# A change to a kernel

A Trainium2 kernel in raw Bass. Each change is traced through the code before it is run; then its result is given, and at the end why.

## The inputs

From the reference program:

~~~python
D_MODEL = 1024
BATCH = 1
SEQ = 512
DEPTH = 2
HEAD_DIM = 64
N_HEADS_A = 8
N_HEADS_B = 8
N_KV_HEADS_B = 2
DILATED_BRANCHES = ((128, 1), (512, 4), (2048, 16))
WINDOW_B = 128
REL_BUCKETS = 32
REL_MAX_DIST = 1024
N_REL_HEADS = N_HEADS_A + N_HEADS_B
D_ATTN_IN = (3 * N_HEADS_A + N_HEADS_B + 2 * N_KV_HEADS_B) * HEAD_DIM
D_ATTN_OUT = (N_HEADS_A + N_HEADS_B) * HEAD_DIM
RWKV_HEAD = 64
RWKV_HEADS = D_MODEL // RWKV_HEAD
DECAY_LORA = 64
AAA_LORA = 64
GATE_LORA = 128
D_FF = 4 * D_MODEL
N_ATTN_LAYERS = (DEPTH + 1) // 2
N_RWKV_LAYERS = DEPTH // 2
NORM_EPS = 1e-6
GN_EPS = 64e-5
NEG_INF = -1e30
F32 = jnp.float32
DEPTH_2 = 1
PLE_DIM = 256
S5_WIDTH = 512
S5_GROUP = 16
S5_GROUPS = S5_WIDTH // S5_GROUP
S5_STATE = 64
S5_DT_MIN = 1e-3
S5_DT_MAX = 1e-1
LRU_WIDTH = 1280
LRU_HEADS = 10
LRU_HEAD_DIM = LRU_WIDTH // LRU_HEADS
LRU_C = 8.0
CONV_WIDTH = 4
IN_COLS = 2 * S5_WIDTH + 2 * LRU_WIDTH + 2 * D_MODEL
_drawn_inputs = setup_inputs
def setup_inputs(seed=0):
    out = dict(first_inputs(seed))
    for name, value in second_inputs(seed + 1).items():
        if name != "x":
            out[name + "_2"] = value
    return out
def setup_inputs(seed=0):
    import zlib
    import numpy as np
    out = dict(_drawn_inputs(seed))
    spreads = {}
    factors = {'attn_sink': 8.0,
     'rk_gn_b': 4.613,
     'rk_w1': 5.709,
     'rk_w2': 6.013,
     's5_a_re_2': 64.0,
     's5_a_im_2': 37.576,
     's5_log_dt_2': 45.056,
     's5_b_re_2': 52.864,
     's5_b_im_2': 54.632,
     's5_c_re_2': 52.768,
     's5_c_im_2': 51.952,
     'conv_b_2': 5.697,
     'lru_b_a_2': 44.761,
     'lru_b_x_2': 8.0,
     'g_post_2': 2.849}
    for name, (base, spread) in spreads.items():
        noise = np.random.default_rng([zlib.crc32(name.encode()), seed]).standard_normal(out[name].shape)
        drawn = base * np.exp(spread * noise) if base else spread * noise
        out[name] = __import__('jax').numpy.asarray(drawn.astype(out[name].dtype))
    for name, factor in factors.items():
        out[name] = (out[name] * factor).astype(out[name].dtype)
    return out
~~~

## The kernel

This version passes the check below. Parts that the changes do not touch are left out, as marked.

~~~python
from contextlib import ExitStack
import numpy as np
import concourse.bass as bass
from concourse import mybir
P = 128
SEQ = 512
D = 1024
DT = D // P
FF = 4 * D
FT = FF // P
HEAD = 64
NORM_EPS = 1e-6
GN_EPS = 64e-5
NEG = -1e30
ARENA = 30800
# ... lines 16 to 24 left out
XT = S5W // P
LRUW = 1280
LT = LRUW // P
CONV = 4
# ... lines 29 to 36 left out
SINK_AT = 4
PAD = SEQ + 2
LPAD = SEQ + CONV - 1
F32 = mybir.dt.float32
F32R = mybir.dt.float32r
ALU = mybir.AluOpType
ACT = mybir.ActivationFunctionType
AX = mybir.AxisListType
DENSE = [
    ("qk", 13, DT), ("v", 5, DT), ("attn_out", DT, DT),
    ("up0a", FT // 2, DT), ("down0a", DT, FT // 2), ("up0b", FT // 2, DT), ("down0b", DT, FT // 2),
    ("r", DT, DT), ("lora_w", 1, DT), ("k", DT, DT), ("lora_a", 1, DT), ("lora_g", 2, DT), ("rv", DT, DT), ("o", DT, DT),
# ... lines 49 to 55 stand in the diff
    for name, n, k in DENSE:
        first_block[name], first_tile[name] = len(last_tile), tile
        units = n * k
        for b in range(-(-units // UPB)):
            last = min(units, (b + 1) * UPB) - 1
            last_tile.append(tile + last // k + 1)
            split += name in SPLIT
            split_count.append(split)
        tile += n
    return first_block, first_tile, last_tile, split_count
FIRST_BLOCK, FIRST_TILE, LAST_TILE, SPLIT_COUNT = plan()
SHAPE = {name: (n, k) for name, n, k in DENSE}
NBLOCKS = len(LAST_TILE)
IN_TILES = ([("s5x", x) for x in range(XT)] + [("lrux", x) for x in range(LT)] + [("gs", x) for x in range(DT)]
            + [("gl", x) for x in range(DT)] + [("s5g", x) for x in range(XT)] + [("lrug", x) for x in range(LT)])
IN_COLUMN = {"s5x": 0, "s5g": XT, "lrux": 2 * XT, "lrug": 2 * XT + LT, "gs": 2 * XT + 2 * LT, "gl": 2 * XT + 2 * LT + DT}
# ... lines 72 to 77 left out
GATED = 2 * DT + XT + LT
# ... lines 79 to 85 left out
for _name, _n in [("norm_g", 8 * DT), ("mu_prev", 6 * DT), ("mu_next", 6 * DT), ("k_k", DT), ("k_a", DT),
                  ("r_k", DT), ("gn_w", DT), ("gn_b", DT), ("w0", 2 * DT), ("a0", 2 * DT), ("g_pre", DT),
                  ("g_post", DT), ("a_re", ST), ("a_im", ST), ("log_dt", ST), ("s5_d", XT),
                  ("conv_w", CONV * LT), ("conv_b", LT), ("b_a", LT), ("b_x", LT), ("lam", LT),
# ... lines 90 to 141 left out
def program(nc, t, out):
    ctx = ExitStack()
    with ctx:
# ... lines 145 to 147 left out
        def sem(name):
            if name not in sems:
                sems[name] = ctx.enter_context(nc.semaphore(name))
            return sems[name]
        def rounded(name, buf, width, first=0, dtype=F32R):
            return nc.alloc_sbuf_tensor_at(name, [P, width], dtype, offset=nc.lookup_mloc(buf).addr + 4 * first)
        ring = sb("ring", RING * BLOCK)
        ring_lo = rounded("ring_lo", ring, RING * BLOCK)
# ... lines 156 to 158 left out
        u_lo = rounded("u_lo", u, DT * PAD)
# ... lines 160 to 164 left out
        der = sb("der", 6 * DT + DT + 8 * ST + 2 * LT)
        s5c = sb("s5c", ST * 2 * 32)
        arena = sb("arena", ARENA)
# ... lines 168 to 170 left out
        top = [0]
        def take(width):
            a = arena[:, top[0]:top[0] + width]
            top[0] += width
            assert top[0] <= ARENA, top[0]
            return a
        def take_rounded(name, width):
            take(width)
            return rounded(name, arena, width, top[0] - width)
        def take_parts(name, width):
            value, low = take(width), rounded(name + "_lo", arena, width, top[0] - width)
            return value, low, take_rounded(name + "_hi", width)
        def bank(b, width=SEQ):
            return ps[:, b * SEQ:b * SEQ + width]
        def tile(buf, i):
            return buf[:, bass.ts(i, SEQ)]
# ... lines 187 to 206 left out
        SP4, SP8 = 56 + 8 * ST, 56 + 8 * ST + LT
        def derived(at, n=1):
            return der[:, at:at + n]
        wbuf = take(DT * SEQ)
        stage0 = top[0]
        qT = take(DT * SEQ)
        kT = take(5 * SEQ)
        vtok = take(4 * 640)
        attnT = take(DT * SEQ)
        bias = [take(SINK_W) for _ in range(4)]
        s_sb = [take(SINK_AT + SEQ) for _ in range(4)]
        p_sb = [take(SINK_AT + SEQ) for _ in range(4)]
# ... lines 219 to 223 left out
        attnT_lo = rounded("attnT_lo", arena, DT * SEQ, bias0 - DT * SEQ)
        attnT_hi = rounded("attnT_hi", arena, DT * SEQ, top[0] - DT * SEQ)
        s5_in = arena[:, bias0:bias0 + ST * 64]
        s5_t = [arena[:, bias0 + ST * (64 + 32 * n):bias0 + ST * (96 + 32 * n)] for n in range(2)]
        tmp0 = bias0 + ST * 128
        top[0] = stage0
        mid, mid_lo, mid_hi = take_parts("mid", FT // 2 * SEQ)
        mlp_u_hi = take_rounded("mlp_u_hi", DT * SEQ)
        relu = [take(SEQ) for _ in range(2)]
        turn_a, turn_b = [take(SEQ) for _ in range(2)], [take(SEQ) for _ in range(2)]
        turn_cs = [take(2 * SEQ) for _ in range(2)]
        top[0] = stage0
        rT = wbuf
        kk = take(DT * SEQ)
        kTr = take(DT * SEQ)
        vTr = take(DT * SEQ)
        lo_w, lo_a = take(SEQ), take(SEQ)
        lo_g = [take(SEQ) for _ in range(2)]
        lora2 = take(6 * P)
        pair0 = top[0]
        mixb = [take(DT * SEQ) for _ in range(2)]
        top[0] = pair0
        ring_hi_values = rounded("ring_hi_values", ring_hi, RING * BLOCK, dtype=F32)
        of_u, of_ring, of_ring_hi = [[b[:, n * SEQ:(n + 1) * SEQ] for n in range(RING * BLOCK // SEQ)]
                                     for b in (u, ring, ring_hi_values)]
        over_mixes = [take(SEQ) for _ in range(2 * DT)]
        beside = [take(SEQ) for _ in range((ARENA - top[0]) // SEQ - 1)] + [rstd[:, :]]
# ... lines 251 to 260 left out
        o_sb, dev = beside[2:4], beside[4:6]
        st_p = [take(CH) for _ in range(2)]
        p_end = [[take(NCH) for _ in range(2)] for _ in range(2)]
        def over_pairs(body):
            def of_pair(i):
                return (lambda per, c=0: i * per + c) if 0 <= i < DT else None
            for i in range(DT):
                body(i % 2, of_pair(i), of_pair(i - 1), of_pair(i + 1))
        def pair_tile(buf, n):
            return buf[:, bass.ds(n(SEQ), SEQ)]
        def pair_col(name, n, d=0):
            return cols[:, bass.ds(n(1, COLS[name] + d * DT), 1)]
# ... lines 273 to 282 stand in the diff
        def s5_pair(j, part):
            at = s5_at + (j % 4 * 4 + 2 * part) * SEQ
            return arena[:, at:at + 2 * SEQ]
        table_at = s5_at + 16 * SEQ
        s5_table = [arena[:, table_at + n * 2 * SEQ:table_at + (n + 1) * 2 * SEQ] for n in range(2)]
        s5b = sq
        sgt = free0[0:2]
        conv = [lrux[:, x * LPAD + CONV - 1:(x + 1) * LPAD] for x in range(LT)]
        conv_sum = free0[6:8]
        lru_a = [u[:, n * SEQ:(n + 1) * SEQ] for n in range(DT)] + free0[6:8]
        rate = [tile(wbuf, n) for n in range(DT)] + [sq[:, n * SEQ:(n + 1) * SEQ] for n in range(2)]
        i_t, fb = free0[2:4], free0[4:6]
        pT = s5g[:, 0:2 * SEQ]
# ... lines 296 to 310 left out
        def tmp(n):
            return arena[:, tmp0 + n * ST:tmp0 + (n + 1) * ST]
        y_ready, y_taken = sem("y_ready"), sem("y_taken")
# ... lines 314 to 316 left out
        def _(sp):
# ... lines 318 to 353 left out
            stream(RING, FIRST_BLOCK["attn_out"] - 1)
# ... lines 355 to 363 left out
            stream(FIRST_BLOCK["attn_out"] - 1, FIRST_BLOCK["attn_out"] + RING)
# ... lines 365 to 368 left out
            stream(FIRST_BLOCK["attn_out"] + RING, FIRST_BLOCK["r"] + RING)
# ... lines 370 to 372 left out
            sp.wait_ge(y_ready, FIRST_TILE["r"])
            load_lora2(0)
            stream(FIRST_BLOCK["r"] + RING, FIRST_BLOCK["o"])
# ... lines 376 to 379 left out
            b0, t0 = FIRST_BLOCK["w_in"], FIRST_TILE["w_in"]
            stream(FIRST_BLOCK["o"], b0 + RING)
# ... lines 382 to 391 left out
            for n in range(RING, len(IN_TILES)):
# ... lines 393 to 395 left out
                sp.wait_ge(y_ready, LAST_TILE[b0 + n - RING])
                slot = (b0 + n) % RING
                sp.dma_start(ring[:, slot * BLOCK:(slot + 1) * BLOCK], t["wall"][b0 + n]).then_inc(landed[slot], 16)
            assert loads == ST
            stream(FIRST_BLOCK["lru"], NBLOCKS)
        @block.tensor
        def _(pe):
            def dense(name, rhs, steps=1, rhs_ready=None, after=None, lead=None, midway=None):
                n, k = SHAPE[name]
                per = n // steps
                b0, t0 = FIRST_BLOCK[name], FIRST_TILE[name]
                def product(i, j, x):
                    unit = j * k + x
                    b = b0 + unit // UPB
                    if unit % UPB == 0 or x == 0:
                        if name in SPLIT:
# ... lines 412 to 419 left out
                    if name in SPLIT:
# ... lines 421 to 426 left out
                def bank_free(i, j):
                    if t0 + j >= 2:
                        pe.wait_ge(y_taken, i * per + (t0 + j - 1))
                def step(i):
                    first = 0
                    if lead is not None:
                        first = LEAD
                        for x in range(k):
                            lead(x)
# ... lines 436 to 441 left out
                    for j in range(first, per):
                        bank_free(i, j)
                        for x in range(k):
                            if midway is not None and x == k // 2:
                                midway(j)
# ... lines 447 to 462 left out
            def tile_before(n):
                return lambda j: mean_square(n, j - 1) if j else None
# ... lines 465 to 479 left out
            dense("qk", lambda x: (tile(attn_u_hi, x), u_lo_tile(x)), lead=split_tile(0))
# ... lines 481 to 515 left out
            pe.wait_ge(y_taken, FIRST_TILE["qk"] + DT + 1)
            scores(0)
            t0, b0 = FIRST_TILE["v"], FIRST_BLOCK["qk"]
            for j in range(5):
                pe.wait_ge(y_taken, t0 + j - 1)
                first = SHAPE["qk"][0] * DT + j * DT
                b = b0 + first // UPB
# ... lines 523 to 534 left out
            pe.wait_ge(y_taken, FIRST_TILE["attn_out"])
# ... lines 536 to 545 left out
            dense("attn_out", lambda x: (tile(attnT_hi, x), tile(attnT_lo, x)),
                  rhs_ready=lambda j, x: pe.wait_ge(sem("attn_split"), 2 * (x % 4) + x // 4 + 1) if j == 0 else None,
                  midway=tile_before(1))
            mean_square(1, DT - 1)
            def mlp(n, first_norm):
                def up(part, **kw):
                    dense(f"up{n}{part}", lambda x: (tile(mlp_u_hi, x), u_lo_tile(x)), **kw)
                def down(half, **kw):
                    dense(f"down{n}{'ab'[half]}", lambda x: (tile(mid_hi, x), tile(mid_lo, x)), rhs_ready=lambda j, x: (
                        pe.wait_ge(sem("mid_split"), FT * n + FT // 2 * half + x + 1) if j == 0 else None), **kw)
                up("a", lead=split_tile(n + 1, first_norm))
                down(0, steps=4)
                up("b", steps=2)
                down(1, midway=tile_before(first_norm + 1))
# ... lines 560 to 590 left out
            for m, (name, _) in enumerate(MIXES):
# ... lines 592 to 598 left out
                if name in ("r", "k", "lora_g"):
                    dense(name, lambda x: tile(mixb[m % 2], x), lead=mix_ready)
                else:
                    dense(name, lambda x: tile(mixb[m % 2], x), rhs_ready=mix_once)
            pe.wait_ge(y_taken, FIRST_TILE["o"])
# ... lines 604 to 646 left out
            def pair(parity, n, prev, nxt):
                F = feats[parity]
# ... lines 649 to 651 left out
                    each_crossed(A[d], F[d]["be"], F[d]["al"]).then_inc(sem("scores_ready"), 1)
# ... lines 653 to 682 left out
                        each_half(B[d], R[d]["TT"], R[d]["X"], l, 1 - d).then_inc(sem("dt_ready"), 1)
# ... lines 684 to 776 left out
            dense("o", lambda x: tile(rT, x), lead=last_outputs, midway=tiles_before)
# ... lines 778 to 781 left out
            def s5_in(p):
# ... lines 783 to 786 left out
                pe.wait_ge(y_taken, FIRST_TILE["w_in"] + p // 2 + 1)
# ... lines 788 to 813 left out
            dense("w_in", lambda x: (tile(in_u_hi, x), u_lo_tile(x)), lead=split_tile(3), after=s5_slot)
            t0, b0 = FIRST_TILE["lru"], FIRST_BLOCK["lru"]
            for n in range(2 * LT):
                pe.wait_ge(y_taken, t0 + n - 1)
                if n % UPB == 0:
                    b = b0 + n // UPB
                    pe.wait_ge(landed[b % RING], 16 * (b // RING + 1))
                at = ((b0 + n // UPB) % RING) * BLOCK + n % UPB * P
                pe.wait_ge(sem("conv_ready"), n // 2 + 1)
                nc.tensor.matmul(bank((t0 + n) % 2), ring[:, at:at + P], conv[n // 2], start=True, stop=True
                                 ).then_inc(y_ready, 1)
# ... lines 825 to 840 stand in the diff
                if n % 2 == 0 and x >= 2:
                    act.wait_ge(sem("sq_used"), DT * n + x - 1)
                nc.scalar.activation(square_tile(n, x), src, ACT.Square).then_inc(sem("sq_ready"), 1)
            def split_high(b, i=0, step=0):
                slot = slice(b % RING * BLOCK, (b % RING + 1) * BLOCK)
                act.wait_ge(landed[b % RING], i * (16 * step // RING) + 16 * (b // RING + 1))
                nc.scalar.activation(ring_hi[:, slot], ring[:, slot], ACT.Copy).then_inc(sem("weights_high"), 1)
            def split_u_high(n, u_hi):
                for x in range(DT):
                    act.wait_ge(sem("normed"), normed_before(n) + x + 1)
                    nc.scalar.activation(tile(u_hi, x), u_tile(x), ACT.Copy).then_inc(sem("u_high"), 1)
# ... lines 852 to 858 left out
            def pre_norm(n):
                for x in range(DT):
                    if n == 0:
                        act.wait_ge(sem("x_loaded"), 16)
                    else:
                        act.wait_ge(sem("h_ready"), (n // 2 - 1) * DT + x + 1)
                    if n in FOLDED:
                        g = col("norm_g", n * DT + x)
                        nc.scalar.activation(tile(mlp_u_hi, x), tile(h, x), ACT.Copy, scale=g).then_inc(sem("u_high"), 1)
# ... lines 868 to 870 left out
            def take_out(name, n, dst=wbuf, splits=0, splits_next=False):
                for x in range(DT):
                    if splits_next and x >= DT - AHEAD:
                        split_high(FIRST_BLOCK[name] + x + AHEAD)
                    if splits and x + AHEAD < DT + splits:
                        split_high(FIRST_BLOCK[name] + x + AHEAD)
                    act.wait_ge(y_ready, FIRST_TILE[name] + x + 1)
                    squares(n, x, bank((FIRST_TILE[name] + x) % 2))
                    nc.scalar.activation(tile(dst, x), bank((FIRST_TILE[name] + x) % 2), ACT.Copy).then_inc(y_taken, 1)
                    if x == DT - 2:
                        load_root()
                root_mean(n)
            def take_tile(name, x, dst, func=ACT.Copy, **kw):
                act.wait_ge(y_ready, FIRST_TILE[name] + x + 1)
                nc.scalar.activation(dst, bank((FIRST_TILE[name] + x) % 2), func, **kw).then_inc(y_taken, 1)
# ... lines 886 to 891 left out
            for x in range(3, DT):
                squares(0, x, tile(h, x))
                if x < 3 + AHEAD + 1:
                    split_high(x - 3)
# ... lines 896 to 902 left out
            nc.scalar.activation(tmp(10)[:, 0:LT], tmp(9)[:, 0:LT], ACT.Exp, scale=-1.0).then_inc(sem("lam_exp"), 1)
            nc.scalar.activation(tmp(1), derived(TH_, ST), ACT.Sin).then_inc(sem("s5_exp"), 1)
            nc.scalar.activation(tmp(2), derived(TH_, ST), ACT.Sin, scale=0.5).then_inc(sem("s5_exp"), 1)
            for x in range(DT):
                if x:
                    split_high(x + AHEAD)
# ... lines 909 to 911 left out
                act.wait_ge(y_ready, FIRST_TILE["qk"] + x + 1)
                nc.scalar.activation(by_block(tile(qT, x))[:, :, ::-1], by_block(bank((FIRST_TILE["qk"] + x) % 2)), ACT.Copy,
                                     scale=float(HEAD) ** -0.5).then_inc(y_taken, 1)
            for x in range(5):
                split_high(DT + x + AHEAD)
                take_tile("qk", DT + x, tile(kT, x))
            for x in range(5):
                split_high(DT + 5 + x + AHEAD)
# ... lines 920 to 934 left out
            def turned(n):
# ... lines 936 to 938 left out
                nc.scalar.activation(pt_sb[n % 4][:, 0:key_width(n)], bank(4 + n % 2, key_width(n)), ACT.Copy
                                     ).then_inc(sem("pt_taken"), 1)
            def output_high(idx):
                act.wait_ge(sem("o_ready"), 4 * (idx + 1))
                nc.scalar.activation(by_block(tile(attnT_hi, idx // 2 + idx % 2 * 4)), head_output(idx), ACT.Copy
# ... lines 944 to 953 left out
            take_out("attn_out", 1, splits=AHEAD)
            def turn_table(j):
# ... lines 956 to 965 left out
                nc.scalar.activation(c, c, ACT.Copy, scale=-2.0, bias=1.0).then_inc(sem("table_step"), 1)
                act.wait_ge(sem("table_step"), 4 * j + 4)
                act.dma_start(tables_dram[j], cs).then_inc(sem(f"table_stored_{j % 2}"), 16)
            def mlp(n, first_norm):
                split_high(FIRST_BLOCK[f"up{n}a"] + AHEAD)
                pre_norm(first_norm)
                def positive(j, i=0):
                    t0 = FIRST_TILE[f"up{n}{'ab'[j // (FT // 2)]}"] + j % (FT // 2)
                    act.wait_ge(y_ready, i * 8 + (t0 + 1))
                    act.wait_ge(y_taken, i * 8 + (t0 - 1))
                    nc.scalar.activation(relu[j % 2], bank(t0 % 2), ACT.Relu).then_inc(sem("relu_ready"), 1)
                def mid_high(j, i=0):
                    act.wait_ge(sem("mid_ready"), i * 8 + (n * FT + j + 1))
                    at = bass.ds(i * (8 * SEQ) + j % (FT // 2) * SEQ, SEQ)
                    nc.scalar.activation(mid_hi[:, at], mid[:, at], ACT.Copy).then_inc(sem("mid_high"), 1)
                for half, part in enumerate("ab"):
                    b0 = FIRST_BLOCK[f"up{n}{part}"]
                    if half == 0:
                        for j in range(LEAD):
                            positive(j)
                        for j in range(FT // 2):
                            if j:
                                split_high(b0 + j + AHEAD)
# ... lines 989 to 991 left out
                    else:
                        with act.Fori(0, 2) as i:
                            for j in range(8):
                                split_high(b0 + j + AHEAD, i, 8)
                                positive(FT // 2 + j, i)
                                mid_high(FT // 2 + j, i)
                    t0, b0 = FIRST_TILE[f"down{n}{part}"], FIRST_BLOCK[f"down{n}{part}"]
                    for x in range(DT):
                        for b in range(b0 + 2 * x + AHEAD, b0 + 2 * x + 2 + AHEAD):
                            if half == 0 or n == 1 or b < b0 + 2 * DT:
                                split_high(b)
                        if half == 0:
                            act.wait_ge(y_ready, t0 + x + 1)
                            nc.scalar.activation(tile(wbuf, x), bank((t0 + x) % 2), ACT.Copy).then_inc(y_taken, 1)
# ... lines 1006 to 1008 left out
                        else:
                            act.wait_ge(y_taken, t0 + x + 1)
# ... lines 1011 to 1017 left out
            def mix_starts(m):
                name, c = MIXES[m]
                if m >= 2:
                    before = MIXES[m - 2][0]
                    act.wait_ge(y_ready, FIRST_TILE[before] + SHAPE[before][0])
                for x in range(DT):
# ... lines 1024 to 1026 left out
                    nc.scalar.activation(tile(mixb[m % 2], x), u_tile(x), ACT.Copy, scale=der[:, at:at + 1]
# ... lines 1028 to 1036 left out
            def feature(n, F, step, d, b=3):
                act.wait_ge(sem("z_ready"), n(6, 2 * step + d + 1))
                z = bank(4 * d + b)
                if step == 0:
                    nc.scalar.activation(F[d]["al"], z, ACT.Sigmoid, bias=pair_col("w0", n, d)
                                         ).then_inc(sem("z_taken"), 1)
                elif step == 1:
                    nc.scalar.activation(F[d]["be"], z, ACT.Sigmoid, bias=pair_col("a0", n, d)
                                         ).then_inc(sem("z_taken"), 1)
                else:
                    nc.scalar.activation(F[d]["g"], z, ACT.Copy).then_inc(sem("z_taken"), 1)
# ... lines 1048 to 1071 left out
            act.wait_ge(y_taken, FIRST_TILE["lora_g"])
            kk_square(0)
            kk_square(1)
            for x in range(2):
                take_tile("lora_g", x, lo_g[x], ACT.Sigmoid)
# ... lines 1077 to 1103 left out
            def taken(dst, src, name):
                nc.scalar.activation(dst, src, ACT.Copy).then_inc(sem(name), 1)
# ... lines 1106 to 1114 left out
            def pair(parity, n, prev, nxt):
                F, G = feats[parity], feats[1 - parity]
# ... lines 1117 to 1119 left out
                for l in range(1, LEVELS):
# ... lines 1121 to 1123 left out
                    if nxt and l <= 2:
                        features(nxt, G, l - 1, 0)
# ... lines 1126 to 1134 left out
                    if l == 5:
                        act.wait_ge(sem("scores_ready"), n(11, 11))
                        for e in range(2):
                            ins = nc.scalar.activation(of_head(v_u[e], e), of_head(bank(3), e), ACT.Copy)
                        ins.then_inc(sem("v_turned"), 1)
                    if nxt and l in (3, 4):
                        decays(nxt, G, l - 3)
                for j in range(NCH):
# ... lines 1143 to 1145 left out
                    for d in range(2):
                        c = j if d == 0 else NCH - 1 - j
                        act.wait_ge(sem("u_ready"), n(16, 2 * j + d + 1))
                        nc.scalar.activation(v_u[1][0:HEAD, c * CH:(c + 1) * CH], bank(4 * d, 2 * CH)[0:HEAD, CH:2 * CH], ACT.Copy
                                             ).then_inc(sem("u_taken_too"), 1)
                    if nxt and j in (5, 6):
                        if prev:
                            act.wait_ge(sem("dir_gated"), prev(2, 2))
                        feature(nxt, G, 2, j - 5, 1)
# ... lines 1155 to 1165 left out
            take_out("o", 5, kTr, splits_next=True)
            mlp(1, 6)
            split_high(FIRST_BLOCK["w_in"] + AHEAD)
            pre_norm(8)
            split_u_high(8, in_u_hi)
            t0 = FIRST_TILE["w_in"]
            for n, (name, x) in enumerate(IN_TILES):
                if 0 < n < len(IN_TILES) - AHEAD:
                    split_high(FIRST_BLOCK["w_in"] + n + AHEAD)
                act.wait_ge(y_ready, t0 + n + 1)
                src = bank((t0 + n) % 2)
                if name == "s5x":
                    nc.scalar.activation(tile(s5x, x), src, ACT.Copy).then_inc(y_taken, 1)
                elif name == "lrux":
                    nc.scalar.activation(lrux[:, x * LPAD + CONV - 1:(x + 1) * LPAD], src, ACT.Copy).then_inc(y_taken, 1)
                elif name in ("gs", "gl"):
                    nc.scalar.activation(tile(gs if name == "gs" else gl, x), src, ACT.Sigmoid).then_inc(y_taken, 1)
                else:
                    k = n - XT - LT - 2 * DT
                    if k == 0:
                        act.wait_ge(sem("s5_out"), S5_PAIRS)
                    if k >= 2:
                        act.wait_ge(y_taken, t0 + n - 1)
                    nc.scalar.activation(sgt[k % 2], src, ACT.Sigmoid).then_inc(sem("silu_sigmoid"), 1)
# ... lines 1190 to 1193 left out
            t0 = FIRST_TILE["lru"]
            act.wait_ge(y_taken, t0)
            act.wait_ge(sem("gelu_ready"), XT)
            for x in range(LT):
                act.wait_ge(y_ready, t0 + 2 * x + 1)
                nc.scalar.activation(rate[x], bank((t0 + 2 * x) % 2), ACT.Sigmoid, bias=col("b_a", x)).then_inc(y_taken, 1)
                act.wait_ge(y_ready, t0 + 2 * x + 2)
                if x >= 2:
                    act.wait_ge(sem("lru_in"), x - 1)
                nc.scalar.activation(i_t[x % 2], bank((t0 + 2 * x + 1) % 2), ACT.Sigmoid, bias=col("b_x", x)).then_inc(y_taken, 1)
            def decay_rates(first, end):
                for x in range(first, end):
                    act.wait_ge(y_taken, t0 + 2 * x + 1)
                    nc.scalar.activation(lru_a[x], rate[x], ACT.Exp, scale=der[:, SP8 + x:SP8 + x + 1]).then_inc(sem("a_ready"), 1)
                    act.wait_ge(sem("a_ready"), x + 1)
                    nc.scalar.activation(rate[x], rate[x], ACT.Tanh, scale=der[:, SP4 + x:SP4 + x + 1]).then_inc(sem("tanh_ready"), 1)
# ... lines 1210 to 1218 stand in the diff
            glu_gate(1)
            decay_rates(7, LT)
            glu_gate(2)
            glu_gate(3)
            for x in range(LT):
                act.wait_ge(sem("tanh_ready"), x + 1)
# ... lines 1225 to 1234 stand in the diff
                nc.scalar.activation(sgt[x % 2], bank((FIRST_TILE["gate"] + x) % 2), ACT.Sigmoid).then_inc(y_taken, 1)
            for x in range(DT):
                act.wait_ge(sem("final"), x + 1)
                act.dma_start(out[:, x * SEQ:(x + 1) * SEQ], tile(gl, x)).then_inc(sem("out_stored"), 16)
            act.wait_ge(sem("out_stored"), 16 * DT)
        @block.vector
        def _(dve):
            V_ = nc.vector
            steps = [0]
            def mark(ins):
                steps[0] += 1
# ... lines 1246 to 1256 left out
            def pre_norm(n, g, split=None, u_hi=None):
                inverse_root(n)
                for x in range(DT + 2):
                    if x < DT:
                        scaled(g, x, tile(h, x), u_tile(x))
                    if split is not None and x >= 2:
                        dve.wait_ge(sem("u_high"), split * DT + x - 1)
                        V_.tensor_tensor(u_lo_tile(x - 2), u_tile(x - 2), tile(u_hi, x - 2).bitcast(F32), ALU.subtract
                                         ).then_inc(sem("u_split"), 1)
            def post_norm(n, g, buf=wbuf, split=None):
                inverse_root(n)
                for x in range(DT + 2):
                    if x < DT:
                        scaled(g, x, tile(buf, x), tile(buf, x))
                    if 1 <= x <= DT:
                        dve.wait_ge(sem("normed"), normed_before(n) + x)
                        V_.tensor_tensor(tile(h, x - 1), tile(h, x - 1), tile(buf, x - 1), ALU.add
                                         ).then_inc(sem("h_ready"), 1)
                    if split is not None and x >= 2:
                        dve.wait_ge(sem("u_high"), split * DT + x - 1)
                        V_.scalar_tensor_tensor(out=u_lo_tile(x - 2), in0=tile(h, x - 2),
                                                scalar=col("norm_g", (n + 1) * DT + x - 2),
                                                in1=tile(mlp_u_hi, x - 2).bitcast(F32), op0=ALU.mult, op1=ALU.subtract
                                                ).then_inc(sem("u_split"), 1)
# ... lines 1281 to 1298 left out
            link(TT(derived(PHL, ST), tmp(4), derived(PHH, ST), ALU.subtract))
            lam, y, z, z2, acc = cs("lam", LT), tmp(10)[:, 0:LT], tmp(11)[:, 0:LT], tmp(12)[:, 0:LT], tmp(13)[:, 0:LT]
            STT(out=tmp(9)[:, 0:LT], in0=lam, scalar=-1.0, in1=lam, op0=ALU.mult, op1=ALU.max).then_inc(sem("lam_abs"), 1)
# ... lines 1302 to 1329 left out
            link(TT(tmp(6), tmp(6), tmp(7), ALU.subtract))
# ... lines 1331 to 1339 left out
            link(TT(cout[:, :, 0, :], ca, cb, ALU.subtract))
# ... lines 1341 to 1356 left out
            link(TS(der[:, SP4:SP4 + LT], z2, 4.0, None, ALU.mult))
            link(TS(der[:, SP8:SP8 + LT], z2, -8.0, None, ALU.mult))
# ... lines 1359 to 1385 left out
            def output_low(idx):
                at = idx // 2 + idx % 2 * 4
                dve.wait_ge(sem("attn_high"), idx + 1)
                TT(by_block(tile(attnT_lo, at)), head_output(idx), by_block(tile(attnT_hi, at).bitcast(F32)), ALU.subtract
# ... lines 1390 to 1398 left out
            post_norm(1, ("norm_g", DT), split=1)
            def phase(j):
# ... lines 1401 to 1406 left out
                link(TT(a, a, b, ALU.subtract))
                link(STT(out=a, in0=iota, scalar=der[:, PHL + j:PHL + j + 1], in1=a, op0=ALU.mult, op1=ALU.add))
                link(TS(b, a, ROUND, -ROUND, ALU.add, ALU.add))
                TT(a, a, b, ALU.subtract).then_inc(sem("s5_phase"), 1)
            def mlp(n, first_norm, g):
                def evacuate(part, j, i=0):
                    t0, done = FIRST_TILE[f"up{n}{part}"], n * FT + "ab".index(part) * FT // 2
                    at = bass.ds(i * (8 * SEQ) + j * SEQ, SEQ)
                    dve.wait_ge(sem("relu_ready"), i * 8 + (done + j + 1))
                    TT(mid[:, at], bank((t0 + j) % 2), relu[j % 2], ALU.mult).then_inc(y_taken, 1)
                def middle(part, j, i=0):
                    t0, done = FIRST_TILE[f"up{n}{part}"], n * FT + "ab".index(part) * FT // 2
                    at = bass.ds(i * (8 * SEQ) + j * SEQ, SEQ)
                    dve.wait_ge(y_taken, i * 8 + (t0 + j + 1))
                    TT(mid[:, at], mid[:, at], bank(6), ALU.mult).then_inc(sem("mid_ready"), 1)
                    dve.wait_ge(sem("mid_high"), i * 8 + (done + j + 1))
                    TT(mid_lo[:, at], mid[:, at], mid_hi[:, at].bitcast(F32), ALU.subtract).then_inc(sem("mid_split"), 1)
# ... lines 1424 to 1442 left out
                t0 = FIRST_TILE[f"down{n}b"]
                for x in range(DT):
                    dve.wait_ge(y_ready, t0 + x + 1)
                    TT(tile(wbuf, x), tile(wbuf, x), bank((t0 + x) % 2), ALU.add).then_inc(y_taken, 1)
                post_norm(first_norm + 1, ("norm_g", (g + 1) * DT))
# ... lines 1448 to 1476 left out
            def features(n, F, ends_at, step):
                for d in range(2):
# ... lines 1479 to 1484 left out
                    elif step == 1:
                        dve.wait_ge(sem("decay_scanned"), n(2, d + 1))
                        TT(r["al"], r["ro"], r["al"], ALU.subtract).then_inc(sem("decay_summed"), 1)
# ... lines 1488 to 1519 left out
            def pair(parity, n, prev, nxt):
                F, G = feats[parity], feats[1 - parity]
# ... lines 1522 to 1530 left out
                    placed("TT", 1, "level", d * LEVELS).then_inc(sem("tt_started"), 1)
# ... lines 1532 to 1534 left out
                for l in range(1, LEVELS):
# ... lines 1536 to 1544 left out
                    if nxt and l in (1, 2):
                        features(nxt, G, p_end[1 - parity], l - 1)
# ... lines 1547 to 1558 left out
                    if l == 4:
                        if prev:
                            out_scaled(prev, G)
                            dve.wait_ge(sem("with_bonus"), prev(2, 2))
                            out_gated(prev, G)
                        if nxt:
                            features(nxt, G, p_end[1 - parity], 2)
                for j in range(NCH):
# ... lines 1567 to 1595 left out
                    if nxt and 3 <= j < 6:
                        features(nxt, G, p_end[1 - parity], j)
# ... lines 1598 to 1603 left out
            post_norm(5, ("norm_g", 5 * DT), kTr, split=2)
            mlp(1, 6, 6)
            pre_norm(8, ("g_pre", 0), 3, in_u_hi)
            t0 = FIRST_TILE["w_in"]
            def convolve(x):
                def tap(n):
                    return lrux[:, x * LPAD + n:x * LPAD + n + SEQ]
                part = conv_sum[x % 2]
                dve.wait_ge(y_taken, t0 + XT + x + 1)
                link(TS(part, tap(0), col("conv_w", x), col("conv_b", x), ALU.mult, ALU.add))
                for n in range(1, CONV):
                    ins = STT(out=part if n < CONV - 1 else conv[x], in0=tap(n), scalar=col("conv_w", n * LT + x),
# ... lines 1616 to 1626 left out
            def s5_state(j):
# ... lines 1628 to 1641 left out
                link(TT(va[:, hi], va[:, hi], vb[:, lo], ALU.subtract))
# ... lines 1643 to 1653 left out
                    skip((p - 3) // 2)
            skip(XT - 1)
            dve.wait_ge(sem("conv_zeroed"), 1)
            first = XT + LT + 2 * DT
            for k in range(XT + LT):
                dst = tile(s5g, k) if k < XT else tile(lrug, k - XT)
                dve.wait_ge(sem("silu_sigmoid"), k + 1)
                if k == 0:
                    dve.wait_ge(y_taken, t0 + first)
                TT(dst, bank((t0 + first + k) % 2), sgt[k % 2], ALU.mult).then_inc(y_taken, 1)
                if k < LT:
# ... lines 1665 to 1675 stand in the diff
                dve.wait_ge(sem("root_ready"), x + 1)
                link(STT(out=b, in0=a, scalar=1.0, in1=rate[x], op0=ALU.add, op1=ALU.mult))
                dve.wait_ge(sem("lru_in"), x + 1)
                TT(b, b, conv[x], ALU.mult).then_inc(sem("lru_b"), 1)
                dve.wait_ge(sem("lru_b"), x + 1)
                link(V_.tensor_tensor_scan(rate[x], a, b, 0.0, ALU.mult, ALU.add))
                TT(tile(lrug, x), tile(lrug, x), rate[x], ALU.mult).then_inc(sem("lru_gated"), 1)
# ... lines 1683 to 1693 stand in the diff
                TT(tile(gl, x), tile(gl, x), sgt[x % 2], ALU.mult).then_inc(sem("gated"), 1)
        @block.gpsimd
        def _(pool):
            G = nc.gpsimd
            up = u[:, :].rearrange("p (t n) -> p t n", t=DT)
            G.memset(up[:, :, 0:1], 0.0).then_inc(sem("pads_zeroed"), 1)
            G.memset(up[:, :, PAD - 1:PAD], 0.0).then_inc(sem("pads_zeroed"), 1)
            def split_low(b, i=0, step=0):
                slot = slice(b % RING * BLOCK, (b % RING + 1) * BLOCK)
                pool.wait_ge(sem("weights_high"), i * step + SPLIT_COUNT[b])
                G.tensor_tensor(ring_lo[:, slot], ring[:, slot], ring_hi[:, slot].bitcast(F32), ALU.subtract
                                ).then_inc(sem("weights_split"), 1)
            def split_stream(first, end):
                assert (end - first) % RING == 0
                with pool.Fori(0, (end - first) // RING) as i:
                    for j in range(RING):
                        split_low(first + j, i, RING)
            for b in range(FIRST_BLOCK["attn_out"] + AHEAD):
                split_low(b)
            pool.wait_ge(sem("s5c_ready"), 1)
            for i in range(4):
                if i:
                    pool.wait_ge(sem("p_ready"), 16 * i)
                for r in range(4):
                    head = i + 4 * (r % 2)
                    G.tensor_copy(s_sb[r][:, SINK_AT - 1:SINK_AT], small[:, 24 + head:25 + head]).then_inc(sem("sink_placed"), 1)
            for b in range(FIRST_BLOCK["attn_out"] + AHEAD, FIRST_BLOCK["up0a"]):
                split_low(b)
            split_stream(FIRST_BLOCK["up0a"], FIRST_BLOCK["r"])
            def stage_v(n):
                G.tensor_copy(v_st, pair_tile(vTr, n)).then_inc(sem("v_staged"), 1)
            def features(n, F, step):
                for d in range(2):
                    r = F[d]
                    if step == 0:
                        pool.wait_ge(sem("kd_factor"), n(2, d + 1))
                        G.tensor_tensor(r["kd"], r["kd"], pair_tile(kTr, n), ALU.mult).then_inc(sem("kd_ready"), 1)
                        G.tensor_tensor(r["be"], r["be"], pair_tile(kk, n), ALU.mult).then_inc(sem("rate_kk"), 1)
                    else:
                        pool.wait_ge(sem("decays_ready"), n(6, 3 * (d + 1)))
                        pool.wait_ge(sem("rate_kk"), n(2, d + 1))
                        G.tensor_tensor(r["be"], r["be"], r["ka"], ALU.mult).then_inc(sem("be_ready"), 1)
                        pool.wait_ge(sem("be_ready"), n(2, d + 1))
                        pool.wait_ge(sem("kd_ready"), n(2, d + 1))
                        G.tensor_tensor(r["ka"], r["ka"], r["kd"], ALU.mult).then_inc(sem("features_p"), 1)
            def units(name, d):
                eye = const("eye", 0, CH).unsqueeze(1).to_broadcast([P, NCH, CH])
                G.tensor_copy(chunks(R[d][name]), eye).then_inc(sem("t_filled" if name == "T" else "tt_filled"), 1)
            def pair(parity, n, prev, nxt):
                def level_mask(l, d):
                    G.tensor_tensor(chunks(R[d]["LM"]), chunks(R[d]["L"]), mask("level", d * LEVELS + l), ALU.mult
# ... lines 1745 to 1767 left out
            pool.wait_ge(y_taken, FIRST_TILE["o"])
            stage_v(first)
            for name in ("TT", "T"):
                for d in range(2):
                    units(name, d)
            over_pairs(pair)
            split_stream(FIRST_BLOCK["up1a"], FIRST_BLOCK["w_in"])
            pool.wait_ge(y_ready, FIRST_TILE["w_in"])
            G.memset(lrux.rearrange("p (t n) -> p t n", t=LT)[:, :, 0:CONV - 1], 0.0).then_inc(sem("conv_zeroed"), 1)
            split_stream(FIRST_BLOCK["w_in"], FIRST_BLOCK["lru"])
            for x in range(LT):
                pool.wait_ge(y_taken, FIRST_TILE["lru"] + 2 * x + 2)
                G.tensor_tensor(conv[x], conv[x], i_t[x % 2], ALU.mult).then_inc(sem("lru_in"), 1)
# ... lines 1781 to 1786 stand in the diff
def units(w):
    k, n = w.shape
    return w.reshape(k // P, P, n // P, P).transpose(2, 0, 1, 3)
def columns(a):
    return np.ascontiguousarray(a.reshape(-1, P).T)
def tiles(a):
    return np.ascontiguousarray(a.reshape(-1, P, a.shape[1]).transpose(1, 0, 2).reshape(P, -1))
def lay_out(**inputs):
    a = {n: np.asarray(v) for n, v in inputs.items()}
    zeros = np.zeros
    wi, wo = a["attn_w_in"][0], a["attn_w_out"][0]
    na = 8 * HEAD
    order = np.concatenate([np.arange(HEAD) + HEAD * hd for pair in range(4) for hd in (pair, pair + 4)])
    qk = np.concatenate([wi[:, 0:na], wi[:, 3 * na:4 * na][:, order], wi[:, na:2 * na], wi[:, 4 * na:4 * na + P]], axis=1)
# ... lines 1801 to 1803 left out
    glu = a["w_glu_2"][0]
    glu = np.concatenate([glu[:, o + x * P:o + (x + 1) * P] for x in range(XT) for o in (S5W, 0)], axis=1)
    lru = np.stack([w[0, n] for n in range(LT) for w in (a["lru_w_a_2"], a["lru_w_x_2"])])[:, None]
    w_in = units(a["w_in_2"][0])
    parts = {"qk": units(qk), "v": units(v), "attn_out": units(wo),
             "lora_w": units(both(a["rk_w1"])), "lora_a": units(both(a["rk_a1"])), "lora_g": units(both(a["rk_g1"])),
             "r": units(a["rk_w_r"][0]), "k": units(a["rk_w_k"][0]), "rv": units(a["rk_w_v"][0]), "o": units(a["rk_w_o"][0]),
             "w_in": np.stack([w_in[IN_COLUMN[name] + x] for name, x in IN_TILES]), "glu": units(glu), "w_bs": units(a["w_bs_2"][0]), "lru": lru,
             "w_bl": units(a["w_bl_2"][0]), "w_out": units(a["w_out_2"][0]), "ple": units(a["w_ple_2"][0]),
             "gate": units(a["w_ple_gate_2"][0])}
    half = FF // 2
    for n in range(2):
        for part, at in (("a", slice(0, half)), ("b", slice(half, FF))):
            parts[f"up{n}{part}"], parts[f"down{n}{part}"] = units(a["mlp_w1"][n][:, at]), units(a["mlp_w2"][n][at])
    wall = zeros((NBLOCKS, P, UPB, P), np.float32)
    for name, n, k in DENSE:
        w = parts[name].reshape(n * k, P, P)
        for x in range(0, n * k, UPB):
            some = w[x:x + UPB]
            wall[FIRST_BLOCK[name] + x // UPB][:, 0:len(some)] = some.transpose(1, 0, 2)
# ... lines 1824 to 1831 left out
    fields = {"norm_g": a["norm_g"], "mu_prev": a["rk_mu_prev"], "mu_next": a["rk_mu_next"], "k_k": a["rk_k_k"],
              "k_a": a["rk_k_a"], "r_k": a["rk_r_k"], "gn_w": a["rk_gn_w"], "gn_b": a["rk_gn_b"], "w0": a["rk_w0"],
              "a0": a["rk_a0"], "g_pre": a["g_pre_2"], "g_post": a["g_post_2"], "a_re": a["s5_a_re_2"],
# ... lines 1835 to 1863 left out
~~~

## The check

Each version is built for the chip and then run in the instruction-level simulator with its race detector on. The run must end, and the outputs must be finite and agree with the reference within bounds. A version can fail by a data race, a semaphore race, a deadlock, NaN or inf, wrong values, a read of memory that it has not written, or a refusal by the build. The simulator fills memory that was never written with NaN and refuses most reads of bytes that still belong to an earlier tile.

## Change 1, to the kernel above

~~~diff
--- before.py
+++ after.py
@@ -49,7 +49,8 @@
     ("up1a", FT // 2, DT), ("down1a", DT, FT // 2), ("up1b", FT // 2, DT), ("down1b", DT, FT // 2),
     ("w_in", 2 * XT + 2 * LT + 2 * DT, DT), ("lru", 2 * LT, 1), ("glu", 2 * XT, XT), ("w_bs", DT, XT), ("w_bl", DT, LT), ("w_out", DT, DT), ("ple", DT, PLE // P), ("gate", DT, DT),
 ]
-SPLIT = {"qk", "v", "attn_out", "w_in", "up0a", "down0a", "up0b", "down0b", "up1a", "down1a", "up1b", "down1b"}
+SPLIT = {"qk", "v", "attn_out", "w_in", "up0a", "down0a", "up0b", "down0b", "up1a", "down1a", "up1b", "down1b",
+         "w_out", "ple", "gate"}
 def plan():
     first_block, first_tile, last_tile, split_count = {}, {}, [], []
     tile = split = 0
@@ -273,10 +274,14 @@
         top[0] = stage0
         in_u_hi = rounded("in_u_hi", arena, DT * SEQ)
         s5x = take(XT * SEQ)
+        gs_lo = rounded("gs_lo", arena, DT * SEQ, top[0])
         gs = take(DT * SEQ)
         gl = take(DT * SEQ)
+        late = arena[:, top[0]:top[0] + DT * SEQ]
         lrux = take(LT * LPAD)
+        take(-LT * LPAD % 8)
         s5_at = top[0]
+        pT_lo, pT_hi = rounded("pT_lo", arena, 2 * SEQ, top[0]), rounded("pT_hi", arena, 2 * SEQ, top[0] + 2 * SEQ)
         s5g = take(XT * SEQ)
         lrug = take(LT * SEQ)
         free0 = [take(SEQ) for _ in range((ARENA - top[0]) // SEQ)]
@@ -825,16 +830,20 @@
             dense("glu", lambda x: tile(s5x, x),
                   rhs_ready=lambda j, x: pe.wait_ge(sem("gelu_ready"), x + 1) if j == 0 else None)
             dense("w_bs", lambda x: tile(s5g, x),
-                  rhs_ready=lambda j, x: pe.wait_ge(sem("s5_gated"), x + 1) if j == 0 else None)
+                  rhs_ready=lambda j, x: pe.wait_ge(y_taken, FIRST_TILE["glu"] + 2 * x + 2) if j == 0 else None)
             dense("w_bl", lambda x: tile(lrug, x),
                   rhs_ready=lambda j, x: pe.wait_ge(sem("lru_gated"), x + 1) if j == 0 else None)
-            dense("w_out", lambda x: tile(gs, x),
-                  rhs_ready=lambda j, x: pe.wait_ge(sem("merged"), x + 1) if j == 0 else None, midway=tile_before(9))
+            dense("w_out", lambda x: (tile(in_u_hi, x), tile(gs_lo, x)),
+                  rhs_ready=lambda j, x: pe.wait_ge(sem("merged_split"), x + 1) if j == 0 else None, midway=tile_before(9))
             mean_square(9, DT - 1)
-            pe.wait_ge(sem("p_loaded"), 16)
-            dense("ple", lambda x: pT[:, x * SEQ:(x + 1) * SEQ])
-            dense("gate", lambda x: tile(h, x),
-                  rhs_ready=lambda j, x: pe.wait_ge(sem("h_ready"), 4 * DT + x + 1) if j == 0 else None)
+            pe.wait_ge(sem("p_split"), 1)
+            dense("ple", lambda x: (tile(pT_hi, x), tile(pT_lo, x)))
+            def h_parts(x):
+                if x < DT - 2:
+                    pe.wait_ge(sem("h_split_pool"), x + 1)
+                else:
+                    pe.wait_ge(sem("h_split_dve"), x - DT + 3)
+            dense("gate", lambda x: (tile(in_u_hi, x), tile(gs_lo, x)), lead=h_parts)
         @block.scalar
         def _(act):
             def squares(n, x, src):
@@ -1210,9 +1219,9 @@
             def glu_gate(x):
                 at = FIRST_TILE["glu"] + 2 * x
                 act.wait_ge(y_ready, at + 1)
-                if x >= 2:
-                    act.wait_ge(sem("s5_gated"), x - 1)
-                nc.scalar.activation(sgt[x % 2], bank(at % 2), ACT.Sigmoid).then_inc(sem("glu_sigmoid"), 1)
+                if x >= 1:
+                    act.wait_ge(y_taken, at)
+                nc.scalar.activation(sgt[x % 2], bank(at % 2), ACT.Sigmoid).then_inc(y_taken, 1)
             decay_rates(0, 4)
             glu_gate(0)
             decay_rates(4, 7)
@@ -1225,10 +1234,30 @@
                 nc.scalar.activation(rate[x], rate[x], ACT.Sqrt).then_inc(sem("root_ready"), 1)
             act.wait_ge(y_ready, FIRST_TILE["w_bl"])
             act.dma_start(pT, t["p"]).then_inc(sem("p_loaded"), 16)
-            take_out("w_out", 9)
+            b0 = FIRST_BLOCK["w_out"]
+            for x in range(DT):
+                if x == 4:
+                    act.wait_ge(sem("p_loaded"), 16)
+                    nc.scalar.activation(pT_hi[:, :], pT, ACT.Copy).then_inc(sem("p_high"), 1)
+                if x in (6, 7):
+                    split_high(b0 + x - 6)
+                act.wait_ge(sem("merged"), x + 1)
+                nc.scalar.activation(tile(in_u_hi, x), tile(gs, x), ACT.Copy).then_inc(sem("merged_high"), 1)
+            take_out("w_out", 9, late, splits=2)
+            b0 = FIRST_BLOCK["gate"]
             for x in range(DT):
                 take_tile("ple", x, tile(gl, x))
+                if x in (1, 3):
+                    split_high(b0 + x // 2)
             for x in range(DT):
+                act.wait_ge(sem("h_ready"), 4 * DT + x + 1)
+                nc.scalar.activation(tile(in_u_hi, x), tile(h, x), ACT.Copy).then_inc(sem("h_high"), 1)
+                if x == 3:
+                    split_high(b0 + 2)
+            split_high(b0 + 3)
+            for x in range(DT):
+                if x + 4 < DT:
+                    split_high(b0 + x + 4)
                 act.wait_ge(y_ready, FIRST_TILE["gate"] + x + 1)
                 if x >= 2:
                     act.wait_ge(sem("gated"), x - 1)
@@ -1665,11 +1694,11 @@
                     convolve(k)
             t0 = FIRST_TILE["glu"]
             for x in range(XT):
+                dve.wait_ge(y_taken, t0 + 2 * x + 1)
+                TT(tile(s5g, x), tile(s5g, x), sgt[x % 2], ALU.mult).then_inc(sem("glu_scaled"), 1)
+                dve.wait_ge(sem("glu_scaled"), x + 1)
                 dve.wait_ge(y_ready, t0 + 2 * x + 2)
-                dve.wait_ge(sem("glu_sigmoid"), x + 1)
-                TT(sgt[x % 2], bank((t0 + 2 * x + 1) % 2), sgt[x % 2], ALU.mult).then_inc(y_taken, 2)
-                dve.wait_ge(y_taken, t0 + 2 * x + 2)
-                TT(tile(s5g, x), tile(s5g, x), sgt[x % 2], ALU.mult).then_inc(sem("s5_gated"), 1)
+                TT(tile(s5g, x), tile(s5g, x), bank((t0 + 2 * x + 1) % 2), ALU.mult).then_inc(y_taken, 1)
             t0 = FIRST_TILE["w_bs"]
             for x in range(LT):
                 a, b = lru_a[x], fb[x % 2]
@@ -1683,11 +1712,21 @@
                 if x < DT:
                     dve.wait_ge(y_ready, t0 + x + 1)
                     TT(tile(gs, x), tile(gs, x), bank((t0 + x) % 2), ALU.mult).then_inc(y_taken, 1)
+            def merged_low(x):
+                dve.wait_ge(sem("merged_high"), x + 1)
+                TT(tile(gs_lo, x), tile(gs, x), tile(in_u_hi, x).bitcast(F32), ALU.subtract).then_inc(sem("merged_split"), 1)
             t0 = FIRST_TILE["w_bl"]
             for x in range(DT):
                 dve.wait_ge(y_ready, t0 + x + 1)
                 TT(tile(gl, x), tile(gl, x), bank((t0 + x) % 2), ALU.mult).then_inc(y_taken, 1)
-            post_norm(9, ("g_post", 0))
+                if x >= 2:
+                    merged_low(x - 2)
+            merged_low(DT - 2)
+            merged_low(DT - 1)
+            post_norm(9, ("g_post", 0), late)
+            for x in range(DT - 2, DT):
+                dve.wait_ge(sem("h_high"), x + 1)
+                TT(tile(gs_lo, x), tile(h, x), tile(in_u_hi, x).bitcast(F32), ALU.subtract).then_inc(sem("h_split_dve"), 1)
             t0 = FIRST_TILE["gate"]
             for x in range(DT):
                 dve.wait_ge(y_taken, t0 + x + 1)
@@ -1781,6 +1820,22 @@
             for x in range(DT):
                 pool.wait_ge(y_taken, FIRST_TILE["w_bl"] + x + 1)
                 G.tensor_tensor(tile(gs, x), tile(gs, x), tile(gl, x), ALU.add).then_inc(sem("merged"), 1)
+                if x == 3:
+                    pool.wait_ge(sem("p_high"), 1)
+                    G.tensor_tensor(pT_lo[:, :], pT, pT_hi[:, :].bitcast(F32), ALU.subtract).then_inc(sem("p_split"), 1)
+                if x >= 5 and x < DT - 1:
+                    split_low(FIRST_BLOCK["w_out"] + x - 5)
+            for x in range(2, DT + 2):
+                split_low(FIRST_BLOCK["w_out"] + x)
+            b0 = FIRST_BLOCK["gate"]
+            split_low(b0)
+            split_low(b0 + 1)
+            for x in range(DT - 2):
+                pool.wait_ge(sem("h_high"), x + 1)
+                G.tensor_tensor(tile(gs_lo, x), tile(h, x), tile(in_u_hi, x).bitcast(F32), ALU.subtract
+                                ).then_inc(sem("h_split_pool"), 1)
+            for x in range(2, DT):
+                split_low(b0 + x)
             for x in range(DT):
                 pool.wait_ge(sem("gated"), x + 1)
                 G.tensor_tensor(tile(gl, x), tile(gl, x), tile(h, x), ALU.add).then_inc(sem("final"), 1)
~~~

### Trace

1. Hunks in the diff's order.
- `SPLIT` gains `w_out`, `ple`, `gate`; `plan()` therefore raises `SPLIT_COUNT` over 8 + 2 + 8 blocks.
- Arena: `gs_lo` over `gs`; `late` over the start of `lrux`; a pad `take(-LT * LPAD % 8)`; `pT_lo`, `pT_hi` over `s5g`.
- PE: `w_bs` waits on `y_taken`; `w_out`, `ple`, `gate` take (hi, lo) pairs; `gate` gets `lead=h_parts`.
- ACT `glu_gate`: increments `y_taken` instead of `glu_sigmoid`.
- ACT tail: copies to `pT_hi` and `in_u_hi`, `split_high` calls, `take_out` into `late`.
- DVE glu: two multiplies into `s5g`, `y_taken` by 1.
- DVE tail: `merged_low`, `post_norm` on `late`, two low halves of `h`.
- Pool tail: `pT_lo`, `split_low` calls, six low halves of `h`.

2. Arena sums. `wbuf` is 0..4096 and `stage0` is 4096. `s5x` ends at 6144, `gs` at 10240, `gl` at 14336, `lrux` (10·515 = 5150) at 19486. -5150 % 8 = 2, so `s5_at` is 19488. `s5g` ends at 21536, `lrug` at 26656. 30800 − 26656 = 4144, so `free0` still has 8 tiles and indices up to 7 hold. `s5_table` ends at 19488 + 20·512 = 29728, inside the arena. Any use of the words above `free0` in the lines left out is not visible; 48 remain where 50 did. `late` is 14336..18432, inside `lrux`.

3. What does `in_u_hi` cover? `rounded("in_u_hi", arena, DT * SEQ)` has `first=0`, so it is `wbuf`, which is also `rate[0..7]`. ACT writes tile x after `merged` >= x+1. Pool posts that after `y_taken` reaches `w_bl`+x+1, so a `w_bl` tile has finished, and its j = 0 pass waited for all ten `lru_gated`. `lru_gated` is posted by the last read of `rate[x]`. The buffer is free, and moving `take_out` to `late` keeps hi intact while `w_out` reads it.

4. Who still uses `lrux` when `late` is written? The `lru` matmuls, Pool's multiply by `i_t`, and `TT(b, b, conv[x], ...)` all precede `lru_gated` through `lru_in` and `lru_b`. ACT writes `late` after `y_ready` of `w_out`, which is later. `post_norm(9, ..., late)` reads what `take_out` wrote. No overlap is found.

5. The glu handshake, with T = FIRST_TILE["glu"]. ACT x=0: waits `y_ready` T+1, writes `sgt[0]`, `y_taken` becomes T+1. DVE x=0: waits T+1, scales `s5g`, waits `glu_scaled` 1, waits `y_ready` T+2, multiplies by the odd-tile bank, `y_taken` T+2. ACT x=1: `act.wait_ge(y_taken, at)` with at = T+2. Last trip: ACT waits T+6, gives T+7; DVE gives T+8. Could two increments on `y_taken` race? Each engine's increment is preceded by a wait on the other's, and ACT's 20 `lru` increments come before on its own queue, so every value has one maker. `sgt` reuse is covered by the same wait. PE tile 2x needs T+2x−1, tile 2x+1 needs T+2x; both are reached without PE. The multiply has one PSUM input, which the Trainium skill's PSUM page allows for VectorE, and `w_bs` tile x waits T+2x+2, the final `s5g` write.

6. `s5g` under `pT`. The DMA waits `y_ready` at FIRST_TILE["w_bl"], when all `w_bs` matmuls are done. `pT_hi` (tiles 2, 3 of `s5g`) is written after `p_loaded` 16. Pool's `pT_lo` is in place over `pT`, after `p_high`. PE waits `p_split`. Each byte is written before its read.

7. Does the merged phase lock up? Pool x=3 posts `merged` 4, then waits `p_high`; ACT at x=4 posts `p_high` before it waits `merged` 5. Pool x=5 posts 6, then `split_low(w_out+0)` needs ACT's x=6 `split_high`, issued before ACT's wait for 7. Pool x=6 and ACT x=7 pair likewise. DVE at x=2 needs `merged_high` 1, at x=6 needs 5, at x=7 needs 6; each needs only `w_bl` tiles already taken. No cycle.

8. Block order on `weights_high`. `AHEAD`, `RING` and `UPB` are in lines left out. `("qk", 13, DT)` with one `split_high` per tile gives 8 units per block. ACT issues `w_out` 0, 1, then `take_out` with `splits=2` issues x + `AHEAD` while below 10. With `AHEAD` = 2 that is 2..9, the six `w_out` blocks left and both `ple` blocks (16 units). This value is inferred, not printed. Pool's `range(2, DT + 2)` matches. `gate`: ACT 0, 1 (ple x=1, 3), 2, 3, then 4..7; Pool 0, 1, then 2..7. Counts are monotone on both queues.

9. Are the slots loaded in time? Taking `RING` = 4: `w_out` 0 needs `w_bl` block 6, units 48..55, tile 5 finished; that needs only w_bl+4 taken. Block 4 at x=2 needs `w_out` tile 0, done. `ple` 0 at x=6 needs `w_out` tile 4, done. `gate` 2 and 3 need `ple` finished, and they follow the `ple` loop. `gate` 4 at x=0 needs gate tile 0, which needs blocks 0 (and 1 beside it) and all of `h_parts`. `gate` 6 at x=2 needs tile 2, whose bank is freed by ACT x=0. Every wait points backwards. A larger ring only loads earlier.

10. The `h` halves. ACT waits `h_ready` 32+x+1, matching four earlier `post_norm` calls of 8. `inverse_root(9)` depends on the last mean square, which PE issues after every `w_out` product; the Trainium skill says matmuls start and complete in program order. So `in_u_hi` and `gs_lo` are no longer being read. Pool writes tiles 0..5, DVE 6 and 7; PE waits `h_split_dve` 1 for x=6 and 2 for x=7. Pool does these before `split_low(b0+2)`, so `gate`'s lead is not held. `final` follows `gate` 7's split, which needs ACT x=3 and DVE's `gated`; no cycle with Pool.

11. `merged_low` writes `gs_lo` in place over `gs` after ACT's read posts `merged_high`. `ple` overwrites `gl` after ACT has seen all eight `merged`. New Pool operands are all SBUF, and the rounded targets are written directly as F32R, in the form already used for `ring_lo` and `u_lo`. Removed `s5_gated` and `glu_sigmoid` have no waiter in the printed lines. Net semaphores rise by six; the total cannot be formed.

12. No fault was found. The riskiest access is the hi write into `in_u_hi` over `rate`, closed by `pe.wait_ge(sem("lru_gated"), x + 1)` through `merged`; the residual risk is the unprinted `AHEAD`. The forecast is a pass.

Verdict before the run: it passes the check (chance of passing: 87 in 100).

### Result

The version passed the check. It also gave the right result on a Trainium2 chip.

## Why change 1 passed

A near version failed with a semaphore race:

~~~text
SemaphoreRace: Activation (I-19155) increments semaphore 101:y_taken from 224 to 225 and is not ordered after DVE (I-23290)'s wait for it >= 224, which can be met by DVE (I-23288) (incremented it to 224) and also by this update: on hardware the wait may pass after either.
~~~

From that version to this one:

~~~diff
--- before.py
+++ after.py
@@ -831,5 +831,5 @@
                   rhs_ready=lambda j, x: pe.wait_ge(sem("gelu_ready"), x + 1) if j == 0 else None)
             dense("w_bs", lambda x: tile(s5g, x),
-                  rhs_ready=lambda j, x: pe.wait_ge(sem("s5_gated"), x + 1) if j == 0 else None)
+                  rhs_ready=lambda j, x: pe.wait_ge(y_taken, FIRST_TILE["glu"] + 2 * x + 2) if j == 0 else None)
             dense("w_bl", lambda x: tile(lrug, x),
                   rhs_ready=lambda j, x: pe.wait_ge(sem("lru_gated"), x + 1) if j == 0 else None)
@@ -1220,6 +1220,6 @@
                 at = FIRST_TILE["glu"] + 2 * x
                 act.wait_ge(y_ready, at + 1)
-                if x >= 2:
-                    act.wait_ge(sem("s5_gated"), x - 1)
+                if x >= 1:
+                    act.wait_ge(y_taken, at)
                 nc.scalar.activation(sgt[x % 2], bank(at % 2), ACT.Sigmoid).then_inc(y_taken, 1)
             decay_rates(0, 4)
@@ -1695,9 +1695,9 @@
             t0 = FIRST_TILE["glu"]
             for x in range(XT):
+                dve.wait_ge(y_taken, t0 + 2 * x + 1)
+                TT(tile(s5g, x), tile(s5g, x), sgt[x % 2], ALU.mult).then_inc(sem("glu_scaled"), 1)
+                dve.wait_ge(sem("glu_scaled"), x + 1)
                 dve.wait_ge(y_ready, t0 + 2 * x + 2)
-                dve.wait_ge(y_taken, t0 + 2 * x + 1)
-                TT(sgt[x % 2], bank((t0 + 2 * x + 1) % 2), sgt[x % 2], ALU.mult).then_inc(y_taken, 1)
-                dve.wait_ge(y_taken, t0 + 2 * x + 2)
-                TT(tile(s5g, x), tile(s5g, x), sgt[x % 2], ALU.mult).then_inc(sem("s5_gated"), 1)
+                TT(tile(s5g, x), tile(s5g, x), bank((t0 + 2 * x + 1) % 2), ALU.mult).then_inc(y_taken, 1)
             t0 = FIRST_TILE["w_bs"]
             for x in range(LT):
~~~

The easiest place to break was `y_taken` in `glu`, which now counts up alternately from two engines: ACT after the sigmoid, DVE after the multiply that reads the PSUM bank. The rule comes from the message: a wait must not be satisfiable by a different increment that is ordered neither after it nor after the increments it counted.

Summing the tiles before `glu` in `DENSE` gives 222, so 224 is the value DVE posts at x = 0. In the near version, `glu_gate(1)` had no wait on `y_taken`; its `s5_gated` wait began at x = 2. PE tile 2 needs only 223, so `y_ready` could release ACT before DVE posted. ACT I-19155 could then supply the 224 that DVE I-23290 awaited from its own I-23288, the x = 0 multiply into `sgt`.

`act.wait_ge(y_taken, at)` for x >= 1 closes this: ACT posts 225 only once the count is 224. Each later ACT post likewise follows the preceding DVE post, and DVE first waits `t0 + 2 * x + 1`. DVE's self-wait on `y_taken` is also gone; `glu_scaled`, with one producer, orders its two multiplies. `w_bs` waits for `FIRST_TILE["glu"] + 2 * x + 2`, the final `s5g` write. The version before the change let DVE alone post, by 2.

The trace in hindsight. Step 5 decided it: it followed ACT and DVE through the alternating counts and asked whether two increments could race, which is the near version's fault.

Two steps have false words. Step 5, "both are reached without PE": T+2x follows DVE's wait on `y_ready` T+2x, so earlier PE tiles are needed; no later one is, so no cycle arises. Step 9, "`gate` 2 and 3 need `ple` finished": at its assumed ring of 4, `gate` 2 needs only `ple` block 0, through tile 3; `gate` 3 needs tile 7.

Steps 8 and 9 rested on an inferred `AHEAD` and an assumed `RING`. Step 3's start of `wbuf` also rests on left-out lines. The pass shows no failure from these.

To carry over. When a change makes two engines take turns incrementing one semaphore, check that every increment after the first hand-over is ordered after the other engine's previous increment or after every wait for it, and that no engine's wait for its own increment can be met by the other's.
